# Splitting the first load of x into two column ranges and starting the first transposed groups earlier

A Trainium2 kernel in raw Bass, reviewed for correctness before it was run.

## The reference

~~~python
import math
import jax, jax.numpy as jnp
from jax import lax
import numpy as np
D_MODEL = 2048
BATCH = 1
SEQ = 256
DEPTH = 2
F32 = jnp.float32
ALPHA = (2.0 * DEPTH) ** 0.25
BETA = (8.0 * DEPTH) ** -0.25
RWKV_HEAD_DIM = 64
RWKV_DIM = D_MODEL // 2
RWKV_HEADS = RWKV_DIM // RWKV_HEAD_DIM
DECAY_LORA = 96
ICL_LORA = 96
GATE_LORA = 256
W_DECAY_SCALE = 0.606531
RWKV_GN_EPS = 64e-5
RWKV_SHIFT_COLS = 3 * RWKV_DIM + DECAY_LORA + ICL_LORA + GATE_LORA
GLA_HEADS = 4
GLA_VDIM = D_MODEL // 2
GLA_KDIM = GLA_VDIM // 2
GLA_DK = GLA_KDIM // GLA_HEADS
GLA_DV = GLA_VDIM // GLA_HEADS
GLA_GATE_LORA = 16
GLA_GATE_NORMALIZER = 16.0
GLA_CHUNK = 64
AB_IN = RWKV_SHIFT_COLS + 2 * GLA_KDIM + GLA_VDIM + GLA_GATE_LORA + GLA_VDIM
AB_OUT = RWKV_DIM + GLA_VDIM
DIFF_HEAD_DIM = 64
DIFF_V_DIM = 2 * DIFF_HEAD_DIM
DIFF_HEADS = D_MODEL // DIFF_V_DIM
DIFF_Q_DIM = DIFF_HEADS * 2 * DIFF_HEAD_DIM
DIFF_VDIM_TOT = DIFF_HEADS * DIFF_V_DIM
Q_BLOCK = 128
ROPE_THETA = 10000.0
D_FF = -(-(8 * D_MODEL) // (3 * 256)) * 256
N_EVEN = (DEPTH + 1) // 2
N_ODD = DEPTH // 2
kernel_name = "bidir_hybrid_rwkv7_gla_diffattn_deepnorm_adaln"
def _split(z, sizes):
    idx = np.cumsum(sizes)[:-1].tolist()
    return jnp.split(z, idx, axis=-1)
def _layer_norm(x, g, b, eps=1e-5):
    xf = x.astype(F32)
    mu = jnp.mean(xf, -1, keepdims=True)
    var = jnp.mean(jnp.square(xf - mu), -1, keepdims=True)
    return ((xf - mu) * lax.rsqrt(var + eps)).astype(x.dtype) * g + b
def _rms_norm(x, g, eps=1e-5):
    xf = x.astype(F32)
    return (xf * lax.rsqrt(jnp.mean(xf * xf, -1, keepdims=True) + eps)).astype(x.dtype) * g
def _l2norm(t, eps=1e-12):
    tf = t.astype(F32)
    return (tf / jnp.maximum(jnp.sqrt(jnp.sum(tf * tf, -1, keepdims=True)), eps)).astype(t.dtype)
def _centred_shift(z):
    zp = jnp.pad(z, ((0, 0), (1, 1), (0, 0)))
    return 0.5 * (zp[:, :-2] + zp[:, 2:])
def _ada(c, w, b):
    mod = jax.nn.silu(c) @ w + b
    shift, scale, gate = jnp.split(mod[:, None, :], 3, axis=-1)
    return shift, scale, gate
def _rwkv7_scan(r, w, k, v, kk, a):
    dt = r.dtype
    xs = tuple(t.astype(F32) for t in (r, w, k, v, kk, a))
    def step(S, inp):
        r_t, w_t, k_t, v_t, kk_t, a_t = inp
        sa = -jnp.einsum('dbhvk,dbhk->dbhv', S, kk_t)
        S = (S * w_t[..., None, :] + sa[..., :, None] * (kk_t * a_t)[..., None, :]
             + v_t[..., :, None] * k_t[..., None, :])
        return S, jnp.einsum('dbhvk,dbhk->dbhv', S, r_t)
    S0 = jnp.zeros(r.shape[1:] + (r.shape[-1],), F32)
    _, y = lax.scan(step, S0, xs)
    return y.astype(dt)
def _rwkv7_mixer(z, mu, w0, w_up, a0, a_up, g_up, k_k, k_a, r_k, gn_g, gn_b):
    B, T, _ = z.shape
    H, N = RWKV_HEADS, RWKV_HEAD_DIM
    z = z + (_centred_shift(z) - z) * mu
    r, k, v, wd, ad, gd = _split(z, (RWKV_DIM, RWKV_DIM, RWKV_DIM, DECAY_LORA, ICL_LORA, GATE_LORA))
    w = jnp.exp(-W_DECAY_SCALE * jax.nn.sigmoid(
        w0[:, None, None, :] + jnp.einsum('btr,drc->dbtc', jnp.tanh(wd), w_up)))
    a = jax.nn.sigmoid(a0 + ad @ a_up)
    g = jax.nn.sigmoid(gd) @ g_up
    heads = lambda t: t.reshape(t.shape[:-1] + (H, N))
    kk = _l2norm(heads(k * k_k))
    k = k * (1.0 + (a - 1.0) * k_a)
    r_h, k_h, v_h, a_h, w_h = heads(r), heads(k), heads(v), heads(a), heads(w)
    tm = lambda t: jnp.moveaxis(t, 1, 0)
    def both(t):
        t = tm(t)
        return jnp.stack([t, t[::-1]], axis=1)
    w_t = jnp.stack([tm(w_h[0]), tm(w_h[1])[::-1]], axis=1)
    y = _rwkv7_scan(both(r_h), w_t, both(k_h), both(v_h), both(kk), both(a_h))
    y = jnp.moveaxis(y[:, 0] + y[::-1, 1], 0, 1)
    y = _layer_norm(y, gn_g.reshape(H, N), gn_b.reshape(H, N), eps=RWKV_GN_EPS)
    y = y + jnp.sum(r_h * k_h * r_k, -1, keepdims=True) * v_h
    return y.reshape(B, T, RWKV_DIM) * g
def _gla_chunked(q, k, v, log_g):
    dt = v.dtype
    q, k, v, log_g = (t.astype(F32) for t in (q, k, v, log_g))
    T = q.shape[-2]
    n = T // GLA_CHUNK
    chunk = lambda t: t.reshape(t.shape[:-2] + (n, GLA_CHUNK, t.shape[-1]))
    q, k, v, log_g = chunk(q), chunk(k), chunk(v), chunk(log_g)
    b = lax.cumsum(log_g, axis=log_g.ndim - 2)
    b_last = b[..., -1:, :]
    qb = q * jnp.exp(b)
    kb = k * jnp.exp(-b)
    mask = jnp.tril(jnp.ones((GLA_CHUNK, GLA_CHUNK), bool))
    att = jnp.where(mask, jnp.einsum('...nid,...njd->...nij', qb, kb), 0.0)
    o = jnp.einsum('...nij,...njv->...niv', att, v)
    kv = jnp.einsum('...ncd,...ncv->...ndv', k * jnp.exp(b_last - b), v)
    decay = jnp.exp(b_last[..., 0, :])
    def step(S, inp):
        dec, kv_n = inp
        return S * dec[..., :, None] + kv_n, S
    S0 = jnp.zeros(kv.shape[:-3] + kv.shape[-2:], F32)
    _, S_prev = lax.scan(step, S0, (jnp.moveaxis(decay, -2, 0), jnp.moveaxis(kv, -3, 0)))
    S_prev = jnp.moveaxis(S_prev, 0, -3)
    o = o + jnp.einsum('...ncd,...ndv->...ncv', qb, S_prev)
    return o.reshape(o.shape[:-3] + (T, o.shape[-1])).astype(dt)
def _gla_mixer(q, k, v, gg, og, gate_up, gate_b, norm_g):
    B, T, _ = q.shape
    H = GLA_HEADS
    log_g = jax.nn.log_sigmoid(jnp.einsum('btr,drc->dbtc', gg, gate_up)
                               + gate_b[:, None, None, :]) / GLA_GATE_NORMALIZER
    def heads(t, dh):
        return jnp.swapaxes(t.reshape(t.shape[:-1] + (H, dh)), -3, -2)
    qh = heads(q, GLA_DK) * (GLA_DK ** -0.5)
    kh, vh, gh = heads(k, GLA_DK), heads(v, GLA_DV), heads(log_g, GLA_DK)
    flip = lambda t: t[..., ::-1, :]
    both = lambda t: jnp.stack([t, flip(t)])
    o = _gla_chunked(both(qh), both(kh), both(vh), jnp.stack([gh[0], flip(gh[1])]))
    o = o[0] + flip(o[1])
    o = _rms_norm(o, norm_g)
    o = jnp.swapaxes(o, 1, 2).reshape(B, T, GLA_VDIM)
    return o * jax.nn.silu(og)
def _mixer_ab(h, w_in, w_out, mu, w0, w_up, a0, a_up, g_up, k_k, k_a, r_k, gn_g, gn_b,
              gate_up, gate_b, norm_g):
    z = h @ w_in
    z_a, q, k, v, gg, og = _split(z, (RWKV_SHIFT_COLS, GLA_KDIM, GLA_KDIM, GLA_VDIM, GLA_GATE_LORA, GLA_VDIM))
    y_a = _rwkv7_mixer(z_a, mu, w0, w_up, a0, a_up, g_up, k_k, k_a, r_k, gn_g, gn_b)
    y_b = _gla_mixer(q, k, v, gg, og, gate_up, gate_b, norm_g)
    return jnp.concatenate([y_a, y_b], -1) @ w_out
def _rope_tables(T, d, dtype):
    inv = ROPE_THETA ** (-jnp.arange(0, d, 2, dtype=F32) / d)
    ang = jnp.arange(T, dtype=F32)[:, None] * inv[None, :]
    return jnp.cos(ang).astype(dtype), jnp.sin(ang).astype(dtype)
def _apply_rope(x, cos, sin):
    cos, sin = cos[:, None, None, :], sin[:, None, None, :]
    x1, x2 = jnp.split(x, 2, axis=-1)
    return jnp.concatenate([x1 * cos - x2 * sin, x2 * cos + x1 * sin], -1)
def _lambda_init(layer):
    return 0.8 - 0.6 * math.exp(-0.3 * layer)
def _mixer_c(h, w_in, w_out, lam_params, subln_g, lambda_init):
    B, T, _ = h.shape
    H, d = DIFF_HEADS, DIFF_HEAD_DIM
    q, k, v = _split(h @ w_in, (DIFF_Q_DIM, DIFF_Q_DIM, DIFF_VDIM_TOT))
    q = q.reshape(B, T, H, 2, d)
    k = k.reshape(B, T, H, 2, d)
    v = v.reshape(B, T, H, DIFF_V_DIM)
    cos, sin = _rope_tables(T, d, q.dtype)
    q, k = _apply_rope(q, cos, sin), _apply_rope(k, cos, sin)
    lp = lam_params.astype(F32)
    lam = jnp.exp(jnp.sum(lp[0] * lp[1])) - jnp.exp(jnp.sum(lp[2] * lp[3])) + lambda_init
    scale = d ** -0.5
    q_blocks = jnp.moveaxis(q.reshape(B, T // Q_BLOCK, Q_BLOCK, H, 2, d), 1, 0)
    def block(q_blk):
        s = jnp.einsum('bqhcd,bkhcd->bhcqk', q_blk, k, preferred_element_type=F32) * scale
        p = jax.nn.softmax(s, axis=-1)
        p = p[:, :, 0] - lam * p[:, :, 1]
        return jnp.einsum('bhqk,bkhv->bqhv', p.astype(v.dtype), v)
    o = lax.map(block, q_blocks)
    o = jnp.moveaxis(o, 0, 1).reshape(B, T, H, DIFF_V_DIM)
    o = _rms_norm(o, subln_g) * (1.0 - lambda_init)
    return o.reshape(B, T, DIFF_VDIM_TOT) @ w_out
def _swiglu(h, w_in, w_out):
    gate, up = jnp.split(h @ w_in, 2, axis=-1)
    return (jax.nn.silu(gate) * up) @ w_out
def setup_inputs(seed: int = 0) -> dict:
    key = jax.random.key(seed)
    ks = iter(jax.random.split(key, 40))
    nrm = lambda shape, s: jax.random.normal(next(ks), shape, F32) * s
    D = D_MODEL
    return {
        "x": nrm((BATCH, SEQ, D), 1.0),
        "c": nrm((BATCH, D), 1.0),
        "ada_w": nrm((DEPTH, 2, D, 3 * D), 0.2 * D ** -0.5),
        "ada_b": nrm((DEPTH, 2, 3 * D), 0.01),
        "ln_g": 1.0 + nrm((DEPTH, 2, D), 0.02),
        "ln_b": nrm((DEPTH, 2, D), 0.02),
        "ffn_w_in": nrm((DEPTH, D, 2 * D_FF), D ** -0.5),
        "ffn_w_out": nrm((DEPTH, D_FF, D), BETA * D_FF ** -0.5),
        "ab_w_in": nrm((N_EVEN, D, AB_IN), D ** -0.5),
        "ab_w_out": nrm((N_EVEN, AB_OUT, D), BETA * AB_OUT ** -0.5),
        "rwkv_mu": jax.random.uniform(next(ks), (N_EVEN, RWKV_SHIFT_COLS), F32),
        "rwkv_w0": jax.random.uniform(next(ks), (N_EVEN, 2, RWKV_DIM), F32, -4.0, 1.0),
        "rwkv_w_up": nrm((N_EVEN, 2, DECAY_LORA, RWKV_DIM), 0.1),
        "rwkv_a0": nrm((N_EVEN, RWKV_DIM), 0.5),
        "rwkv_a_up": nrm((N_EVEN, ICL_LORA, RWKV_DIM), ICL_LORA ** -0.5),
        "rwkv_g_up": nrm((N_EVEN, GATE_LORA, RWKV_DIM), GATE_LORA ** -0.5),
        "rwkv_k_k": 0.85 + nrm((N_EVEN, RWKV_DIM), 0.1),
        "rwkv_k_a": 1.0 + nrm((N_EVEN, RWKV_DIM), 0.1),
        "rwkv_r_k": nrm((N_EVEN, RWKV_HEADS, RWKV_HEAD_DIM), 0.1),
        "rwkv_gn_g": 1.0 + nrm((N_EVEN, RWKV_DIM), 0.02),
        "rwkv_gn_b": nrm((N_EVEN, RWKV_DIM), 0.02),
        "gla_gate_up": nrm((N_EVEN, 2, GLA_GATE_LORA, GLA_KDIM), GLA_GATE_LORA ** -0.5),
        "gla_gate_b": nrm((N_EVEN, 2, GLA_KDIM), 1.0),
        "gla_norm_g": 1.0 + nrm((N_EVEN, GLA_DV), 0.02),
        "diff_w_in": nrm((N_ODD, D, 2 * DIFF_Q_DIM + DIFF_VDIM_TOT), D ** -0.5),
        "diff_w_out": nrm((N_ODD, DIFF_VDIM_TOT, D), BETA * DIFF_VDIM_TOT ** -0.5),
        "diff_lambda": nrm((N_ODD, 4, DIFF_HEAD_DIM), 0.1),
        "diff_subln_g": 1.0 + nrm((N_ODD, DIFF_V_DIM), 0.02),
    }
def reference(x, c, ada_w, ada_b, ln_g, ln_b, ffn_w_in, ffn_w_out, ab_w_in, ab_w_out,
              rwkv_mu, rwkv_w0, rwkv_w_up, rwkv_a0, rwkv_a_up, rwkv_g_up, rwkv_k_k, rwkv_k_a,
              rwkv_r_k, rwkv_gn_g, rwkv_gn_b, gla_gate_up, gla_gate_b, gla_norm_g,
              diff_w_in, diff_w_out, diff_lambda, diff_subln_g):
    for i in range(DEPTH):
        j = i // 2
        shift, scale, gate = _ada(c, ada_w[i, 0], ada_b[i, 0])
        h = x * (1.0 + scale) + shift
        if i % 2 == 0:
            y = _mixer_ab(h, ab_w_in[j], ab_w_out[j], rwkv_mu[j], rwkv_w0[j], rwkv_w_up[j],
                          rwkv_a0[j], rwkv_a_up[j], rwkv_g_up[j], rwkv_k_k[j], rwkv_k_a[j],
                          rwkv_r_k[j], rwkv_gn_g[j], rwkv_gn_b[j],
                          gla_gate_up[j], gla_gate_b[j], gla_norm_g[j])
        else:
            y = _mixer_c(h, diff_w_in[j], diff_w_out[j], diff_lambda[j], diff_subln_g[j],
                         _lambda_init(i))
        x = _layer_norm(ALPHA * x + (1.0 + gate) * y, ln_g[i, 0], ln_b[i, 0])
        shift, scale, gate = _ada(c, ada_w[i, 1], ada_b[i, 1])
        h = x * (1.0 + scale) + shift
        y = _swiglu(h, ffn_w_in[i], ffn_w_out[i])
        x = _layer_norm(ALPHA * x + (1.0 + gate) * y, ln_g[i, 1], ln_b[i, 1])
    return x
_drawn_inputs = setup_inputs
def setup_inputs(seed=0):
    import zlib
    import numpy as np
    out = dict(_drawn_inputs(seed))
    spreads = {}
    factors = {'ada_b': 3.552,
     'rwkv_w_up': 4.433,
     'rwkv_k_k': 7.293,
     'rwkv_k_a': 3.36,
     'rwkv_gn_g': 8.0,
     'rwkv_gn_b': 8.0,
     'gla_gate_up': 3.569,
     'gla_norm_g': 8.0,
     'diff_subln_g': 8.0}
    for name, (base, spread) in spreads.items():
        noise = np.random.default_rng([zlib.crc32(name.encode()), seed]).standard_normal(out[name].shape)
        drawn = base * np.exp(spread * noise) if base else spread * noise
        out[name] = __import__('jax').numpy.asarray(drawn.astype(out[name].dtype))
    for name, factor in factors.items():
        out[name] = (out[name] * factor).astype(out[name].dtype)
    return out
~~~

## The kernel before

This version passed the check below.

Parts that the change does not touch are left out, as marked.

~~~python
from contextlib import ExitStack
import numpy as np
import concourse.bass as bass
from concourse import mybir
ALU = mybir.AluOpType
ACT = mybir.ActivationFunctionType
F32 = mybir.dt.float32
F32R = mybir.dt.float32r
AX_X = mybir.AxisListType.X
P = 128
D = 2048
SEQ = 256
NT = SEQ // P
KT = D // P
W = 512
UK = 4
D_FF = 5632
FG = D_FF // W
HN = 64
RW = D // 2
PAIRS = RW // P
LORA = 96
GATE = 256
Z_WD = 3 * RW
Z_AD = Z_WD + LORA
Z_GD = Z_AD + LORA
Z_Q = Z_GD + GATE
GH = 4
DK = 128
DV = 256
Z_K = Z_Q + GH * DK
Z_V = Z_K + GH * DK
Z_GG = Z_V + GH * DV
GLORA = 16
Z_OG = Z_GG + GLORA
Z = Z_OG + GH * DV
ABC = -(-Z // W)
CH = 64
NCH = SEQ // CH
NU = 2 * NCH
LEVELS = 5
HB = 32
DH = 16
ALPHA = (2.0 * 2) ** 0.25
DECAY = 0.606531
LAMBDA_INIT = 0.8 - 0.6 * float(np.exp(-0.3))
EPS = 1e-5
GN_EPS = 64e-5
T_LN_G, T_LN_B = 0, 64
T_MU, T_W0, T_A0, T_KK, T_KA, T_RK, T_GNG, T_GNB = 128, 156, 172, 180, 188, 196, 204, 212
T_GB, T_NG, T_SUB, T_C = 220, 228, 230, 231
T_ADA = 247
T_N = T_ADA + 192
TABS = (0, 128, 247, 343, 439)
C_ID, C_ONES, C_HEADS, C_SCORE, C_GLA, C_LEVEL, C_RESET, C_COS, C_SIN = (
    0, 128, 256, 384, 640, 896, 896 + 2 * CH + 8 * HB, 896 + 2 * CH + 8 * HB + SEQ, 896 + 2 * CH + 8 * HB + SEQ + 64)
C_I2 = C_SIN + 64
C_FOLD = C_I2 + CH
C_OWN = C_FOLD + P
C_N = C_OWN + CH
# ... lines 61 to 94 left out
def build_trunk(nc, x_in, c_in, ada_w, ada_b, ln_g, ln_b, ffn_w_in, ffn_w_out, ab_w_in, ab_w_out,
# ... lines 96 to 98 left out
    with ExitStack() as ctx:
        def sb(name, shape, dt=F32, stack=ctx):
            return stack.enter_context(nc.sbuf_tensor("s_" + name, shape, dt))
        def sem(name):
            return ctx.enter_context(nc.semaphore(name))
# ... lines 104 to 161 left out
        R_GB = sb("R_GB", [P, 2, NU, P], stack=r2)
        R_AT = sb("R_AT", [P, 2, NU, 2, CH], stack=r2)
        R_VV = sb("R_VV", [P, 2, NCH, CH], stack=r2)
        R_D = sb("R_D", [P, NU, CH], stack=r2)
        R_C0 = sb("R_C0", [P, NU, CH], stack=r2)
        R_W = sb("R_W", [P, NU, HB], stack=r2)
        R_V = sb("R_V", [P, NU, HB], stack=r2)
        R_Q = sb("R_Q", [P, NU, HB], stack=r2)
        R_WF = sb("R_WF", [P, NU, CH], stack=r2)
        R_U = sb("R_U", [P, NU, CH], stack=r2)
        R_S = sb("R_S", [P, NCH - 1, 2, CH], stack=r2)
        R_X = sb("R_X", [P, 2, CH], stack=r2)
# ... lines 174 to 200 left out
        L_S = adawf[:, 1024:2560].rearrange("p (d c n) -> p d c n", d=2, n=DV)
# ... lines 202 to 209 left out
        R_KR = rawf[:, 0:3 * NU * P].rearrange("p (b u n) -> p b u n", b=3, n=P)
        R_GA = rawf[:, 3 * NU * P:6 * NU * P].rearrange("p (b u n) -> p b u n", b=3, n=P)
        R_up = rawf[:, 6 * NU * P:6 * NU * P + 5 * P].rearrange("p (a n) -> p a n", n=P)
        R_lora = xf[:, 4:8]
        R_AB = [xf[:, 8 + 4 * b:12 + 4 * b].rearrange("p k (u s n) -> p (k u) s n", s=2, n=CH) for b in range(2)]
# ... lines 215 to 218 left out
        pa = ctx.enter_context(nc.psum_tensor("pa", [P, 2, W], F32))
        pb = ctx.enter_context(nc.psum_tensor("pb", [P, 2, W], F32))
        py = ctx.enter_context(nc.psum_tensor("py", [P, 2, W], F32))
        pt = ctx.enter_context(nc.psum_tensor("pt", [P, 2, W], F32))
# ... lines 223 to 249 left out
        PA_SKIP = {0: 0, C_DIFF: C_DIFF - (17 + FG)}
        BLOCKS = ((0, 0), (1, 0), (0, 1), (1, 1), (2, 0), (0, 2), (1, 2), (2, 1), (0, 3), (1, 3), (2, 2), (2, 3))
        TURNED = tuple(b for b, (j, g) in enumerate(BLOCKS) if j < 2)
        HEAD_AT = (10, 12, 14, 16, 18, 20, 22, 24, 30, 32, 34, 36, 42, 43, 44, 45)
        PAIR_AT = (19, 24, 31, 36, 43, 44, 47, 48)
        PAIR_SOON = 4
        PART_AT = (7, 9, 11, 13, 15, 17, 19, 21, 23, 25, 27, 28, 29, 30, 31, 33)
        UNITS = 4 * len(BLOCKS)
        OUT_UNITS = ((0, 0), (0, 1), (0, 2), (1, 0), (1, 1), (1, 2), (0, 3), (1, 3),
                     (2, 0), (2, 1), (2, 2), (2, 3), (3, 0), (3, 1), (3, 2), (3, 3))
        OUT_GATE, OUT_LOAD = 53, 53
# ... lines 261 to 266 left out
        JOBS = (0, 4)
        LORA_BLOCK = Z_WD // W
        BLOCK_ORDER = (ABC - 1, LORA_BLOCK, *(c for c in range(ABC - 1) if c != LORA_BLOCK))
        FIRST_UNITS = 4 * ABC
        QK = KT // 4
        JOB_STEPS = 1 + len(JOBS) * 17
        EARLY = sorted([(ABC * s + 2 + i, s + 1, i) for s in range(3) for i in range(8)]
                       + [(q, 4, i) for i, q in enumerate((13, 14, 24, 26, 27, 37, 39, 40))]
                       + [(q, 5, i) for i, q in enumerate((43, 44, 45, 46, 48, 49, 50, 51))])
        EARLY_AT = [q for q, g, i in EARLY]
        EARLY_IN = [sum(32 if g < 4 else 16 for q, g, i in EARLY[slot::2]) for slot in range(2)]
        ROW_LOADS = 32
        ROWS_IN = {-2: 2, -1: 2, 0: 4, 1: 4, 2: 4, 3: 2, 4: 4, 5: 4, 6: 4, 7: 2}
        PART_STEPS = JOB_STEPS + 2 * len(EARLY) - 48
        PART_IN = [n + 16 * (ROW_LOADS // 2) - 16 * 24 for n in EARLY_IN]
        FIRST_JOBS = len(JOBS) + 5 - 3
        const_in = sem("const_in")
        rows_zero = sem("rows_zero")
        rows_in = sem("rows_in")
        x_in_sem = sem("x_in_sem")
        tab_turned = sem("tab_turned")
        tab_copied = sem("tab_copied")
# ... lines 289 to 464 left out
        def high(act, c, s, width=W):
            act.wait_ge(raw_in[s], c * 16 + (16 * len(JOBS) + 16))
            act.wait_ge(unit_done, c * 4 + s + 1)
            act.activation(wh[:, s % 2, :, 0:width], raw[:, s, :, 0:width], ACT.Copy).then_inc(hi_done, 1)
        def low(dve, c, s, width=W):
            dve.wait_ge(hi_done, c * 4 + s + 1)
            dve.tensor_tensor(wl[:, s % 2, :, 0:width], raw[:, s, :, 0:width],
# ... lines 472 to 499 left out
        def part_step(dve, u, half, slot, k, taken=None, frm=None):
            frm = adaw[:, slot] if frm is None else frm
            dve.wait_ge(wide_in[slot], half * 16 + (PART_IN[slot] + 16))
            if isinstance(k, int) and k == 0:
                if taken is not None:
                    dve.wait_ge(ada_cols, FIRST_JOBS + taken)
                dve.tensor_scalar(wide[:], frm, silu_c[:, 0:1], None, ALU.mult).then_inc(ada_step, 1)
# ... lines 507 to 522 left out
        def early_cols(pe, g, bank=None):
            bank = pt[:, 1] if bank is None else bank
            last = max(n for n in range(len(EARLY)) if EARLY[n][1] == g)
            pe.wait_ge(ada_step, JOB_STEPS + 2 * last + 2)
# ... lines 527 to 538 left out
        def half_store(dve, g, bank=None):
            bank = pt[:, 1] if bank is None else bank
            at = 32 + (g - 4) * 8
            dve.wait_ge(ada_cols, len(JOBS) + g)
# ... lines 543 to 584 left out
        def fold_cols(pe, g, n, bank=None):
            bank = pt[:, 1] if bank is None else bank
            pe.wait_ge(fold_ready, n)
            pe.wait_ge(ada_out, g + FIRST_JOBS)
            pe.matmul(bank[:, 0:64], cst[:, C_FOLD:C_FOLD + P], folded[:], start=True, stop=True).then_inc(ada_cols, 1)
        def fold_store(dve, g, bank=None):
            bank = pt[:, 1] if bank is None else bank
            dve.wait_ge(ada_cols, g + (FIRST_JOBS + 1))
            for b in range(4):
# ... lines 594 to 597 left out
        def cond_cols(pe, j, first=False, bank=None):
            pe.wait_ge(ada_step, j * 17 + 18)
            if not first:
                pe.wait_ge(ada_out, j)
            bank = pt[:, 1] if bank is None else bank
            for m in range(4):
                mm = pe.matmul(bank[:, m:m + 1], asum[:, m * P:(m + 1) * P], ones[:, 0:1], start=(m == 0),
                               stop=True, skip_group_check=True)
            mm.then_inc(ada_cols, 1)
        def cond_store(dve, j, bank=None):
            bank = pt[:, 1] if bank is None else bank
            at = JOBS[j] * 4
            dve.wait_ge(ada_cols, j + 1)
            dve.tensor_tensor(ada_flat[:, at:at + 4], bank[:, 0:4], tab[:, T_ADA + at:T_ADA + at + 4],
                              ALU.add).then_inc(ada_out, 1)
        def multiply(pe, c, s, lhs, bank, width=W, start=True, stop=True, tile0=None, k0=None,
                     free=None, groups=None, first=None, mid=None):
            if first is None:
                pe.wait_ge(lo_done, c * 4 + s + 5)
            hi, lo = lhs
            for i in range(NT):
                if free is not None:
                    pe.wait_ge(free[0], free[1] * 2 + 1 + i)
                for k in range(UK):
                    if first is not None and i == 0 and k == 0:
                        pe.wait_ge(lo_first, first)
                    if first is not None and i == 0 and k == 2:
                        pe.wait_ge(lo_done, c * 4 + s + 5)
                    if groups is not None and i == 0 and k % 2 == 0:
                        pe.wait_ge(h_lo, groups + k // 2 + 1)
                    kk = (k0 if k0 is not None else UK * s) + k
                    a_hi, a_lo = hi[:, kk, i * P:(i + 1) * P], lo[:, kk, i * P:(i + 1) * P]
                    w_hi, w_lo = wh[:, s % 2, k, 0:width], wl[:, s % 2, k, 0:width]
# ... lines 631 to 633 left out
                    mm = pe.matmul(o, a_lo, w_hi, start=False, stop=stop and k == UK - 1)
                if i == 0 and tile0 is not None:
                    mm.then_inc(tile0, 1)
                if i == 0 and mid is not None:
                    mid()
            mm.then_inc(unit_done, 1)
        def project(pe, c, n, lhs, done, free, bank, width=W, call=None, between=None, ready=None, mid=None):
            for s in range(4):
                if ready is not None:
                    pe.wait_ge(ready, 2 * s + 2)
                multiply(pe, c, s, lhs, bank, width, start=(s == 0), stop=(s == 3), tile0=done if s == 3 else None,
                         free=(free, n) if s == 0 else None, groups=None if call is None else 8 * call + 2 * s,
                         first=call if s == 0 else None, mid=None if mid is None else lambda s=s: mid(s))
                if between is not None:
                    between(s)
        def turn_bank(call, g):
            return (py, pb, pt)[g % 3] if call else pb if g == 1 else (py, pt)[g % 2]
        def turn_pe(pe, call, groups):
            for g in groups:
# ... lines 653 to 659 left out
                for j in range(2):
                    for i in range(NT):
                        mm = pe.transpose(turn_bank(call, g)[:, j, i * P:(i + 1) * P],
                                          xt[:, i, (2 * g + j) * P:(2 * g + j + 1) * P], ident)
                mm.then_inc(tr_done, 1)
        def turn_project(pe, call, c, n):
            turn_pe(pe, call, range(0, 3))
            project(pe, c, n, (hth, htl), pa_done, pa_free, pa, call=call,
                    mid=lambda s: turn_pe(pe, call, (range(3, 4), range(4, 6), range(6, 8), ())[s]))
        def turn_act(act, call, c, groups=range(0, 8)):
            shift = small[:, 16:32] if call else ada[:, 0, 0:16]
            for g in groups:
# ... lines 672 to 680 left out
                act.activation(hth[:, k], src, ACT.Identity, scale=small[:, k:k + 1], bias=shift[:, k:k + 1])
                act.wait_ge(h_scaled, n + 1)
                act.activation(hth[:, k - 1], htmp[:, g % 2, 0], ACT.Copy).then_inc(h_hi, 1)
                if g == 3 and call:
                    high(act, c, 2)
                if g == 5 and call:
                    high(act, c, 3)
        def factors_dve(dve, sub):
            dve.tensor_scalar(small[:, 0:16], ada[:, sub, 16:32], 1.0, None, ALU.add)
            dve.drain()
            if sub:
                g, b = T_LN_G + 16 * (sub - 1), T_LN_B + 16 * (sub - 1)
                dve.tensor_tensor(small[:, 16:32], small[:, 0:16], tab[:, b:b + 16], ALU.mult)
                dve.drain()
                dve.tensor_tensor(small[:, 16:32], small[:, 16:32], ada[:, sub, 0:16], ALU.add)
                dve.tensor_tensor(small[:, 0:16], small[:, 0:16], tab[:, g:g + 16], ALU.mult)
                dve.drain()
        def first_factors(dve, s):
            dve.drain()
            dve.tensor_scalar(small[:, QK * s:QK * s + QK], ada[:, 0, KT + QK * s:KT + QK * s + QK], 1.0, None, ALU.add)
            dve.drain()
        def turn_dve(dve, call, c, part=None):
            shift = small[:, 16:32] if call else ada[:, 0, 0:16]
            def normal(q):
                if q == 0:
                    dve.wait_ge(end_rstd, call)
                cols = slice(q * W, (q + 1) * W)
                for i in range(NT):
                    ins = dve.tensor_scalar(xt[:, i, cols], xt[:, i, cols], small[:, 88 + 2 * i:89 + 2 * i],
                                            small[:, 38 + i:39 + i], ALU.subtract, ALU.mult)
                ins.then_inc(x_ready, 1)
            def scaled(g):
                k = 2 * g
                dve.wait_ge(tr_done, call * 8 + g + 1)
                if g >= 2:
                    dve.wait_ge(h_lo, call * 8 + g - 1)
                dve.tensor_scalar(htmp[:, g % 2, 0], turn_bank(call, g)[:, 0, 0:SEQ], small[:, k:k + 1], shift[:, k:k + 1],
                                  ALU.mult, ALU.add).then_inc(h_scaled, 1)
            def lower(g):
                dve.wait_ge(h_hi, call * 8 + g + 1)
                dve.tensor_tensor(htl[:, 2 * g:2 * g + 2, :], htmp[:, g % 2],
                                  hth[:, 2 * g:2 * g + 2, :].bitcast(F32), ALU.subtract).then_inc(h_lo, 1)
            def two_groups(g):
                scaled(g)
                scaled(g + 1)
                lower(g)
                lower(g + 1)
            if part is not None:
                two_groups(2 * part)
                return
            normal(0)
            normal(1)
            scaled(0)
            low_first(dve, c, 0)
            lower(0)
            scaled(1)
            low_first(dve, c, 1)
            lower(1)
            for g in (2, 4, 6):
                if g == 4:
                    normal(2)
                    normal(3)
                if g > 2:
                    low(dve, c, g // 2)
                scaled(g)
                lower(g)
                if g == 2:
                    low(dve, c, 1)
                scaled(g + 1)
                lower(g + 1)
# ... lines 751 to 782 left out
        def end_block(dve, n, q):
# ... lines 784 to 792 left out
            for i in range(NT):
                dve.scalar_tensor_tensor(xt[:, i, cols], xt[:, i, cols], ALPHA, ysum[:, i, cols], ALU.mult, ALU.add)
            dve.drain()
            for i in range(NT):
                dve.bn_stats(stats[:, i, q], xt[:, i, cols])
        def end_last(dve, i, bank, free, scale):
            cols = slice(3 * W, 4 * W)
            dve.tensor_tensor(ysum[:, i, cols], bank, gate_bc[:, cols], ALU.mult).then_inc(free, 1)
            dve.drain()
            dve.scalar_tensor_tensor(xt[:, i, cols], xt[:, i, cols], scale, ysum[:, i, cols], ALU.mult, ALU.add)
            dve.drain()
            dve.bn_stats(stats[:, i, 3], xt[:, i, cols])
        def end_dve(dve, n):
            dve.drain()
# ... lines 807 to 814 left out
        def end_norm(pool, n):
            pool.wait_ge(end_var, n + 1)
            pool.tensor_tensor(small[:, 38:40], small[:, 34:36], small[:, 95:96].to_broadcast((P, NT)),
                               ALU.pow).then_inc(end_rstd, 1)
        def end_pool(pool, n, between=None):
            pool.wait_ge(ln_in, n * 32 + 32)
            quarters = [(i, slice(q * W, (q + 1) * W)) for q in range(4) for i in range(NT)]
            for m, (i, cols) in enumerate(quarters):
                if m == 0:
                    pool.wait_ge(h_lo, 8 * n + (12 if between is not None else 16))
                    pool.sem_inc(passed, 1)
                elif between is not None and m in (4, 6):
                    pool.wait_ge(h_lo, 8 * n + 10 + m)
                    pool.sem_inc(passed, 1)
                pool.tensor_tensor(xt[:, i, cols], xt[:, i, cols], lng[:, cols], ALU.mult)
            pool.drain()
            if between is not None:
                for i, cols in quarters[4:8]:
                    pool.tensor_tensor(xt[:, i, cols], xt[:, i, cols], lnb[:, cols], ALU.add)
                pool.drain().then_inc(x_partly, 1)
                between()
                quarters = quarters[0:4]
            for i, cols in quarters:
                pool.tensor_tensor(xt[:, i, cols], xt[:, i, cols], lnb[:, cols], ALU.add)
            pool.drain().then_inc(x_scaled, 1)
        def out_sp(sp, c0, wv, first=0):
# ... lines 841 to 844 left out
            end_load(act, n)
            for q in range(4):
                for s in range(4):
                    if q or s >= ahead:
                        high(act, c0 + q, s)
                    if q and s == 0:
                        bank = pa if q > 1 else py
                        act.wait_ge(pa_done, n0 + q)
                        act.activation(ysum[:, 0, (q - 1) * W:q * W], bank[:, 0], ACT.Copy).then_inc(pa_free, 1)
                        act.wait_ge(unit_done, (c0 + q) * 4 + 2)
                        act.activation(ysum[:, 1, (q - 1) * W:q * W], bank[:, 1], ACT.Copy).then_inc(pa_free, 1)
                    g = 4 * q + s - 3
                    if 0 <= g < 4:
                        gate_act(act, n, g, pb[:, g % 2])
        def out_dve(dve, c0, n0, n, ahead=0):
            for q in range(4):
                for s in range(4):
                    if q or s >= ahead:
                        low(dve, c0 + q, s)
                    if q and s == 2:
                        if n == 0:
                            dve.wait_ge(x_in_sem, 32)
                        dve.wait_ge(pa_free, 2 + 2 * (n0 + q))
                        end_block(dve, n, q - 1)
            dve.wait_ge(pa_done, n0 + 4)
            end_last(dve, 0, pa[:, 0], pa_free, ALPHA)
            dve.wait_ge(unit_done, (c0 + 4) * 4 + 2)
            end_last(dve, 1, pa[:, 1], pa_free, ALPHA)
        def out_pe(pe, c0, n0, n, last):
            for q in range(4):
                for s in range(4):
                    if q == 0 and s == 0:
                        continue
                    if q == 0:
                        pe.wait_ge(split_lo, 2 * s + 2)
                    multiply(pe, c0 + q, s, (hth, htl), pa if q else py, start=(s == 0), stop=(s == 3),
                             tile0=pa_done if s == 3 else None, free=(pa_free, n0 + q) if s == 0 and q > 1 else None,
                             mid=last if (q, s) == (0, 1) else None)
                    if (q, s) == (0, 2):
                        pe.wait_ge(head_done, GH)
                    if 0 <= 4 * q + s - 1 < 4:
                        gate_pe(pe, n, 4 * q + s - 1, pb[:, (s - 1) % 2])
        def rotate(pool, b, half):
# ... lines 888 to 964 left out
        def ffn_dve(dve, c0, f, u0, n_end, p0):
# ... lines 966 to 987 left out
            for n in range(4, 8):
                low(dve, c0 + n // 4, n % 4)
            low(dve, c0 + 2, 0)
            product(0, c0, f)
            product(1, c0, f)
            lower(f)
            dve.wait_ge(ysum_zero, 1 if f == 0 else 2)
            def step(g, pair=None, odd=0, last=False):
# ... lines 996 to 999 left out
                for n in range(1, 8):
                    low(dve, c + n // 4, n % 4)
                    if pair is not None:
                        part(n - 1)
                low(dve, c + 2, 0)
                product(0, c, g + f)
                product(1, c, g + f)
                for q in range(1, 4):
                    low(dve, c + 2, q)
                    add(c + 2, q - 1, g * 4 + (u0 - 4 + q - 1))
                    if q < 3 and pair is not None and not odd:
                        part(6 + q)
                    if q == 2 and last:
# ... lines 1013 to 1015 left out
                    if q == 3 and odd and not last:
                        fold_sum(dve)
                low(dve, c + 3, 0)
                add(c + 2, 3, g * 4 + (u0 - 1))
                if last:
# ... lines 1021 to 1036 left out
            for q in range(1, 4):
                low(dve, c0 + 32, q)
                add(c0 + 32, q - 1, u0 + 40 + q - 1)
                end_block(dve, n_end, q - 1)
# ... lines 1041 to 1044 left out
            for i in range(NT):
                dve.scalar_tensor_tensor(xt[:, i, cols], xt[:, i, cols], ALPHA, ysum[:, i, cols], ALU.mult, ALU.add)
            dve.drain()
            dve.wait_ge(py_done, u0 + 44)
# ... lines 1049 to 1051 left out
        def ffn_pe(pe, c0, f, u0, n, p0):
            def turn(g):
# ... lines 1054 to 1059 left out
                mm.then_inc(gu_turned, 1)
            def output(c, u, g, lhs=(guh, gul), between=None):
                pe.wait_ge(gul_ready, g + 1)
                for q in range(4):
                    multiply(pe, c, q, lhs, py, tile0=py_done, k0=0, free=(py_free, u + q))
                    if between is not None:
                        between(q)
            turn_project(pe, n, c0, n_of[f])
            project(pe, c0 + 1, f, (hth, htl), pb_done, pb_free, pb)
            turn(f)
            def step(g, last=None):
# ... lines 1071 to 1073 left out
                project(pe, c + 1, g + f, (hth, htl), pb_done, pb_free, pb)
                output(c + 2, g * 4 + (u0 - 4), g + (f - 1), between=last)
                if last is None:
                    turn(g + f)
            def last(q):
# ... lines 1079 to 1100 left out
        LASTW = Z - (ABC - 1) * W
# ... lines 1102 to 1109 left out
            yield T_MU + 24, rwkv_mu[0:1, Z_WD:Z_AD]
            yield T_MU + 25, rwkv_mu[0:1, Z_AD:Z_GD]
            yield T_MU + 26, rwkv_mu[0, Z_GD:Z_Q].rearrange("(k p) -> k p", p=P)
            yield T_W0, rwkv_w0[0].rearrange("a (k p) -> (a k) p", p=P)
            yield T_A0, rwkv_a0[0].rearrange("(k p) -> k p", p=P)
            yield T_KK, rwkv_k_k[0].rearrange("(k p) -> k p", p=P)
            yield T_KA, rwkv_k_a[0].rearrange("(k p) -> k p", p=P)
            yield T_RK, rwkv_r_k[0].rearrange("(k h) n -> k (h n)", h=2)
            yield T_GNG, rwkv_gn_g[0].rearrange("(k p) -> k p", p=P)
            yield T_GNB, rwkv_gn_b[0].rearrange("(k p) -> k p", p=P)
            yield T_GB, gla_gate_b[0].rearrange("a (k p) -> (a k) p", p=P)
            yield T_NG, gla_norm_g[0].rearrange("(k p) -> k p", p=P)
            yield T_SUB, diff_subln_g[0:1, :]
            ab = ada_b.rearrange("a b (k p) -> (a b k) p", p=P)
            yield T_ADA, ab[0:96]
            yield T_ADA + 96, ab[96:192]
        @block.sync
        def _(sp):
            for j, job in enumerate(JOBS):
                for s in range(4):
                    load_first(sp, j, s, cond[0, job, s])
            sp.dma_start(xt[:], x_in[0].rearrange("(i p) d -> p i d", p=P)).then_inc(x_in_sem, 16)
            for q in range(FIRST_UNITS):
                c, s = block_of(q)
                if q < 4:
                    sp.wait_ge(ada_step, len(JOBS) * 17 + (4 * q - 12))
                load_unit(sp, q // 4, q % 4, ab_w[s, :, :, c * W:c * W + width_of(c)], width_of(c), first=q < 4)
                if q == 4:
                    sp.dma_start(cst[:, C_HEADS:C_N], consts[:, C_HEADS:C_N]).then_inc(const_in, 16)
                for n in range(len(EARLY)):
                    if q == (min(EARLY_AT[n - 2] + 3, FIRST_UNITS - 1) if n >= 2 else n + 1):
                        early_load(sp, n)
            for b in range(ROW_LOADS):
                if b == ROW_LOADS - 1:
                    sp.wait_ge(rk_turned, PAIRS)
                    sp.dma_start(L_up[0:GLORA], gla_gate_up[0].rearrange("a r n -> r a n")).then_inc(gla_in, 16)
                row_load(sp, b)
            ab_wo = ab_w_out[0].rearrange("(s i p) n -> s p i n", p=P, i=UK)
            sp.wait_ge(tail_done, PAIRS)
            for s in range(4):
                load_unit(sp, 13, s, ab_wo[s, :, :, 0:W])
            out_sp(sp, 13, ab_wo, first=1)
            ffn_sp(sp, C_FFN0, 0, 48, 5)
            dw = diff_w_in[0].rearrange("(s i p) n -> s p i n", p=P, i=UK)
            for u in range(48):
                j, g = BLOCKS[u // 4]
                load_unit(sp, u // 4 + C_DIFF, u % 4, dw[u % 4, :, :, j * D + g * W:j * D + (g + 1) * W])
                if u - 3 in PART_AT:
                    k = PART_AT.index(u - 3)
# ... lines 1159 to 1169 left out
            for half in range(2):
                for i in range(NT):
                    sp.wait_ge(out_ready, 2 * half + i + 1)
                    cols = slice(half * D // 2, (half + 1) * D // 2)
                    sp.dma_start(out_v[:, i, cols], xt[:, i, cols]).then_inc(out_sem, 16)
            sp.wait_ge(out_sem, 64)
        @block.gpsimd
        def _(pool):
# ... lines 1178 to 1233 left out
            def norm(m):
# ... lines 1235 to 1240 left out
                pool.tensor_tensor(s[:, :, 18:20], s[:, :, 22:24], s[:, :, 12:14], ALU.mult).then_inc(at_rstd, 1)
            def turned_block(b, between=None):
                pool.wait_ge(pa_free, 2 + 2 * (17 + FG + b + 1))
                pool.sem_inc(passed, 1)
                rotate(pool, b, 0)
                if between is not None:
                    norm(between)
                rotate(pool, b, 1)
            end_pool(pool, 1, between=lambda: (turned_block(0), turned_block(1)))
            turned_block(2)
            turned_block(3)
            norm(0)
            turned_block(5, between=1)
            turned_block(6)
            norm(2)
            turned_block(8, between=3)
            turned_block(9)
            for m in range(4, DH // 2):
                norm(m)
            end_norm(pool, 2)
            end_pool(pool, 2)
            pool.memset(ysum[:], 0.0).then_inc(ysum_zero, 1)
            end_norm(pool, 3)
        @block.scalar
        def _(act):
            act.dma_start(cst[:, 0:C_HEADS], consts[:, 0:C_HEADS]).then_inc(const_in, 16)
            act.dma_start(rows[0:KT, 4], c_in[0].rearrange("(k p) -> k p", p=P)).then_inc(const_in, 16)
            act.wait_ge(rows_zero, 1)
            for n, (col, src) in enumerate(vectors()):
                if n == 6:
                    act.wait_ge(tab_turned, 1)
                    act.activation(silu_c[:], pa[:, 1, 0:KT], ACT.Silu).then_inc(silu_ready, 1)
                tile = max(i for i in range(4) if TABS[i] <= col)
                r = col - TABS[tile]
                act.dma_start(rows[r:r + src.shape[0], tile, 0:src.shape[1]], src).then_inc(rows_in, 16)
            act.wait_ge(tab_turned, 2)
            act.activation(tab[:], pa[:, 0, 0:T_N], ACT.Copy).then_inc(tab_copied, 1)
            high(act, 0, 0)
            high(act, 0, 1)
            turn_act(act, 0, 0, range(0, 2))
            def rounded(q):
                high(act, q // 4, q % 4, width_of(block_of(q)[0]))
            w_up_v = rwkv_w_up[0].rearrange("a r n -> r a n")
            g_up_v = rwkv_g_up[0].rearrange("(i p) n -> p i n", p=P)
            def load_up(n):
                if n:
                    act.wait_ge(up_done, 2 * n)
                else:
                    act.wait_ge(lo_done, FIRST_UNITS + 4)
                act.dma_start(R_up[0:LORA, 0:2, :], w_up_v[:, :, n * P:(n + 1) * P]).then_inc(up_in, 16)
                act.dma_start(R_up[0:LORA, 2, :], rwkv_a_up[0][:, n * P:(n + 1) * P]).then_inc(up_in, 16)
                act.dma_start(R_up[:, 3:5, :], g_up_v[:, :, n * P:(n + 1) * P]).then_inc(up_in, 16)
            def first_bank(q):
                return (pa, pb)[q % 2]
            def front_part(q):
                c = block_of(q)[0]
                return z[:, 0, c * W:c * W + width_of(c)], first_bank(q)[:, 0, 0:width_of(c)]
            for q in range(FIRST_UNITS):
                c, s = block_of(q)
                if q % ABC == ABC - 2 and s < 3:
                    turn_act(act, 0, 0, range(2 * s + 2, 2 * s + 4))
                if q == FIRST_UNITS - 1:
                    load_up(0)
# ... lines 1304 to 1586 left out
            act.wait_ge(split_lo, 8)
            act.dma_start(xt[:], x_in[0].rearrange("(i p) d -> p i d", p=P)).then_inc(x_in_sem, 16)
            out_act(act, 13, 13, 0, ahead=4)
            high(act, C_FFN0, 0)
            high(act, C_FFN0, 1)
            turn_act(act, 1, C_FFN0)
            ffn_act(act, C_FFN0, 0, 17, 1)
            high(act, C_DIFF, 0)
            high(act, C_DIFF, 1)
            turn_act(act, 2, C_DIFF)
            act.wait_ge(x_ready, 8)
            act.dma_start(A_lam[0:1, 0:256], diff_lambda.rearrange("a b n -> a (b n)")).then_inc(lam_in, 16)
# ... lines 1599 to 1683 left out
                    evicted(b, 0)
                if o in (6, 7, 11):
                    out_evicted({6: 0, 7: 1, 11: 2}[o], 0)
            high(act, C_FFN1, 0)
            high(act, C_FFN1, 1)
            turn_act(act, 3, C_FFN1)
            ffn_act(act, C_FFN1, FG, n_of[FG], 3)
        @block.vector
        def _(dve):
            dve.sem_inc(lo_done, 4)
            dve.sem_inc(ada_step, 1)
            dve.wait_ge(silu_ready, 1)
            for j in range(len(JOBS)):
                cond_unit(dve, j, 0)
                cond_unit(dve, j, 1)
                if j:
                    dve.wait_ge(tab_copied, 1)
                    cond_store(dve, j - 1)
                cond_unit(dve, j, 2)
                cond_unit(dve, j, 3)
                cond_sum(dve, j, first=j == 0)
            low(dve, 0, 0)
            cond_store(dve, len(JOBS) - 1)
            first_factors(dve, 0)
            turn_dve(dve, 0, 0, part=0)
            def summed(q):
                c = block_of(q)[0]
                cols = slice(c * W, c * W + width_of(c))
                dve.wait_ge(unit_done, q + 3)
                dve.wait_ge(z1_out, min(q - ABC + 1, ABC))
                dve.tensor_tensor(z[:, 1, cols], z[:, 1, cols], (pa, pb)[q % 2][:, 1, 0:width_of(c)],
                                  ALU.add).then_inc(z1_summed, 1)
            def lora_mix():
                dve.wait_ge(lora_padded, 1)
                for lo, hi, n in ((0, 2, LORA), (2, 4, P)):
                    dve.tensor_tensor(R_lora[0:n, lo:hi], R_pad[0:n, lo:hi, 0:SEQ], R_pad[0:n, lo:hi, 2:2 + SEQ], ALU.add)
                dve.drain()
                for j in range(4):
                    n = LORA if j < 2 else P
                    dve.tensor_scalar(R_lora[0:n, j], R_lora[0:n, j], hmu[0:n, 24 + j:25 + j], None, ALU.mult)
                dve.drain()
                for j in range(4):
                    n = LORA if j < 2 else P
                    ins = dve.scalar_tensor_tensor(R_lora[0:n, j], R_pad[0:n, j, 1:1 + SEQ], omu[0:n, 24 + j:25 + j],
                                                   R_lora[0:n, j], ALU.mult, ALU.add)
                ins.then_inc(lora_mixed, 1)
                dve.drain().then_inc(lora_ready, 1)
            for q in range(FIRST_UNITS):
                s, m = divmod(q, ABC)
                if q:
                    low(dve, q // 4, q % 4, width_of(block_of(q)[0]))
                if q - 2 >= ABC:
                    summed(q - 2)
# ... lines 1737 to 1739 left out
                if s < 3 and m == ABC - 1:
                    turn_dve(dve, 0, 0, part=s + 1)
                if q == 43:
                    half_store(dve, 4)
# ... lines 1744 to 2038 left out
            states(3)
            low(dve, 13, 0)
            gated(2)
            split_low(2)
            split_low(3)
            low(dve, 13, 1)
            split_low(4)
            split_low(5)
            gated(3)
            split_low(6)
            low(dve, 13, 2)
            split_low(7)
            low(dve, 13, 3)
            out_dve(dve, 13, 13, 0, ahead=4)
            end_dve(dve, 0)
            turn_dve(dve, 1, C_FFN0)
            ffn_dve(dve, C_FFN0, 0, 0, 1, 48)
            end_dve(dve, 1)
            turn_dve(dve, 2, C_DIFF)
            def lam_products():
                dve.wait_ge(lam_in, 16)
# ... lines 2060 to 2120 left out
            for w in range(3, UNITS + 16):
# ... lines 2122 to 2134 left out
                if o < 15:
                    low(dve, C_DIFF + (w + 1) // 4 if o < -1 else C_OUT1 + (o + 1) // 4, (w + 1) % 4)
                if w - 3 in PAIR_AT[0:PAIR_SOON]:
                    normed(PAIR_AT.index(w - 3))
# ... lines 2139 to 2189 left out
        def _(pe):
# ... lines 2191 to 2200 left out
            cond_cols(pe, 1)
            pe.wait_ge(x_in_sem, 16)
            turn_pe(pe, 0, range(0, 2))
            def first_unit(q):
# ... lines 2205 to 2791 left out
INPUTS = ["x", "c", "ada_w", "ada_b", "ln_g", "ln_b", "ffn_w_in", "ffn_w_out", "ab_w_in", "ab_w_out",
# ... lines 2793 to 2795 left out
def kernel(**inputs):
# ... lines 2797 to 2800 left out
    for name in INPUTS:
        a = np.ascontiguousarray(inputs[name])
        arrays[f"in_{name}"] = a
        args.append(nc.dram_tensor(f"in_{name}", a.shape, mybir.dt.from_np(a.dtype), kind="ExternalInput").ap())
    arrays["in_constants"] = constants()
    args.append(nc.dram_tensor("in_constants", (P, C_N), F32, kind="ExternalInput").ap())
    out = nc.dram_tensor("out_0", (1, SEQ, D), F32, kind="ExternalOutput").ap()
# ... lines 2808 to 2811 left out
~~~

## The change

The change shortens the start of the kernel. Only the first 512 columns of x, which the first two transpose groups need, are loaded ahead of the weight units. The other 1536 columns follow after the fourth unit's load. ScalarE turns groups 0 and 1 before it rounds unit 1, and VectorE scales both groups before it makes unit 0's low part, so the first matmul's operands are ready sooner. The later wait for the reload of x is raised to count the extra transfer.

~~~diff
--- before.py
+++ after.py
@@ -698,9 +698,9 @@
         def first_factors(dve, s):
             dve.drain()
             dve.tensor_scalar(small[:, QK * s:QK * s + QK], ada[:, 0, KT + QK * s:KT + QK * s + QK], 1.0, None, ALU.add)
             dve.drain()
-        def turn_dve(dve, call, c, part=None):
+        def turn_dve(dve, call, c, part=None, between=None):
             shift = small[:, 16:32] if call else ada[:, 0, 0:16]
             def normal(q):
                 if q == 0:
                     dve.wait_ge(end_rstd, call)
@@ -722,8 +722,10 @@
                                   hth[:, 2 * g:2 * g + 2, :].bitcast(F32), ALU.subtract).then_inc(h_lo, 1)
             def two_groups(g):
                 scaled(g)
                 scaled(g + 1)
+                if between is not None:
+                    between()
                 lower(g)
                 lower(g + 1)
             if part is not None:
                 two_groups(2 * part)
@@ -862,9 +864,9 @@
                     if q or s >= ahead:
                         low(dve, c0 + q, s)
                     if q and s == 2:
                         if n == 0:
-                            dve.wait_ge(x_in_sem, 32)
+                            dve.wait_ge(x_in_sem, 48)
                         dve.wait_ge(pa_free, 2 + 2 * (n0 + q))
                         end_block(dve, n, q - 1)
             dve.wait_ge(pa_done, n0 + 4)
             end_last(dve, 0, pa[:, 0], pa_free, ALPHA)
@@ -1127,14 +1129,17 @@
         def _(sp):
             for j, job in enumerate(JOBS):
                 for s in range(4):
                     load_first(sp, j, s, cond[0, job, s])
-            sp.dma_start(xt[:], x_in[0].rearrange("(i p) d -> p i d", p=P)).then_inc(x_in_sem, 16)
+            x_v = x_in[0].rearrange("(i p) d -> p i d", p=P)
+            sp.dma_start(xt[:, :, 0:W], x_v[:, :, 0:W]).then_inc(x_in_sem, 16)
             for q in range(FIRST_UNITS):
                 c, s = block_of(q)
                 if q < 4:
                     sp.wait_ge(ada_step, len(JOBS) * 17 + (4 * q - 12))
                 load_unit(sp, q // 4, q % 4, ab_w[s, :, :, c * W:c * W + width_of(c)], width_of(c), first=q < 4)
+                if q == 3:
+                    sp.dma_start(xt[:, :, W:D], x_v[:, :, W:D]).then_inc(x_in_sem, 16)
                 if q == 4:
                     sp.dma_start(cst[:, C_HEADS:C_N], consts[:, C_HEADS:C_N]).then_inc(const_in, 16)
                 for n in range(len(EARLY)):
                     if q == (min(EARLY_AT[n - 2] + 3, FIRST_UNITS - 1) if n >= 2 else n + 1):
@@ -1275,10 +1280,10 @@
                 act.dma_start(rows[r:r + src.shape[0], tile, 0:src.shape[1]], src).then_inc(rows_in, 16)
             act.wait_ge(tab_turned, 2)
             act.activation(tab[:], pa[:, 0, 0:T_N], ACT.Copy).then_inc(tab_copied, 1)
             high(act, 0, 0)
+            turn_act(act, 0, 0, range(0, 2))
             high(act, 0, 1)
-            turn_act(act, 0, 0, range(0, 2))
             def rounded(q):
                 high(act, q // 4, q % 4, width_of(block_of(q)[0]))
             w_up_v = rwkv_w_up[0].rearrange("a r n -> r a n")
             g_up_v = rwkv_g_up[0].rearrange("(i p) n -> p i n", p=P)
@@ -1701,12 +1706,11 @@
                     cond_store(dve, j - 1)
                 cond_unit(dve, j, 2)
                 cond_unit(dve, j, 3)
                 cond_sum(dve, j, first=j == 0)
-            low(dve, 0, 0)
             cond_store(dve, len(JOBS) - 1)
             first_factors(dve, 0)
-            turn_dve(dve, 0, 0, part=0)
+            turn_dve(dve, 0, 0, part=0, between=lambda: low(dve, 0, 0))
             def summed(q):
                 c = block_of(q)[0]
                 cols = slice(c * W, c * W + width_of(c))
                 dve.wait_ge(unit_done, q + 3)
~~~

## The check

The check is the build for the chip, then a run in the instruction-level simulator with its race detector on. The run must end, and the outputs must be finite and agree with the reference within bounds. The ways it can end:

A. it passes
B. a data race: two accesses to the same memory (SBUF, PSUM or DRAM) that nothing orders, a PSUM bank conflict among them
C. a semaphore race: a wait that different increments can meet, or an increment or clear that is not ordered with a wait and can change what the wait sees
D. deadlock or hang: instructions wait on each other for ever, whether the build finds the cycle, the simulator stops, or the run times out
E. NaN or inf turns up in an output or on the way
F. wrong values: finite, but they differ from the reference by more than the check allows
G. a read of memory that was never written or still holds another tile's data, or an access out of bounds
H. the build refuses the kernel: no space, an operand or instruction that the hardware rules do not allow, or a check of the builder such as low-precision accumulation
I. the chip stops the program with an error

## The review, before the run

**The split x load (least trusted).** Before, one DMA filled all of `xt`, and `pe.wait_ge(x_in_sem, 16)` covered every later transpose of call 0. Now `x_in_sem` reaches 16 from `xt[:, :, 0:W]`, 32 from `xt[:, :, W:D]`, and 48 from ScalarE's reload.

`turn_pe` reads `xt[:, i, (2 * g + j) * P:(2 * g + j + 1) * P]`. Groups 0 and 1 read columns 0 to 511, exactly the first part. Groups 2 to 7 read columns 512 to 2047, which the second DMA writes. The diff has no hunk in the TensorE block, so the only visible wait there for x is still 16. An unshown old wait for 32 cannot cover call 0. In the old kernel 32 was reached only by ScalarE's reload after `split_lo` 8, so such a wait would have hung.

**Could something else order the second part?** ABC is 13. ScalarE turns groups 2 and 3 at q = 11, long after the second DMA is issued behind unit 3, so the data has almost certainly landed and the values would be right.

The available chain is indirect. TensorE waits on `lo_done`, VectorE on `hi_done`, and ScalarE on `raw_in[s]` of units 4 and later, whose DMAs are issued from SP after the x tail. That proves those unit loads landed, not the x tail. The Trainium skill, "DMA: Bandwidth & Descriptors", says completion is not FIFO per issuing engine and that only a DMA's own full increment shows that its data landed. Nothing shown before group 2 waits for `x_in_sem` 32. The write of `xt[:, :, W:D]` and the transposes' reads are therefore unordered unless the detector treats the SP queue as in-order.

**The same semaphore with two transfers in flight.** SP issues the tail after `ada_step` 34 (`len(JOBS) * 17 + (4 * q - 12)` at q = 3). TensorE reaches its x wait after `cond_cols(pe, 1)`, which needs 35. Nothing orders TensorE's wait before the tail's issue, nor the first part's completion before it. Increments of both DMAs may be mixed into the first 16. This could be reported as a semaphore race, or as a data race on groups 0 and 1.

**The reload.** 16 + 16 + 16 = 48, and `dve.wait_ge(x_in_sem, 48)` matches. Leaving 32 there would have let VectorE pass before the reload. Safe.

**ScalarE order.** `high(act, 0, 0)` still precedes the turn, so `low(dve, 0, 0)` finds `hi_done` at 1. `high(act, 0, 1)` moves after the turn. Its consumer `low` at q = 1 comes after part 0 on VectorE. Safe.

**VectorE order and deadlock.** The sequence is `scaled(0)`, `scaled(1)`, `low(0, 0)`, `lower(0)`, `lower(1)`. Both `h_scaled` increments come before VectorE waits for `h_hi`, so ScalarE can finish both groups. `scaled` needs only `tr_done`, which needs only the first x part. `lo_done` goes from its seed of 4 to 5 as before. No cycle found.

**Buffers and banks.** `htmp[:, g % 2]` gives groups 0 and 1 separate halves. `turn_bank` puts them in `py` and `pb`, while `cond_cols` uses `pt[:, 1]` by default. `first_factors` still drains before and after writing `small`. `low` writes only `wl`. Safe.

**Shapes and bounds.** Both DMAs have matching [128, 2, 512] and [128, 2, 1536] patterns that together cover `xt`. No arithmetic, dtype or allocation changes, so numerics, build rules and NaN are not at risk if the data has landed.

The place that deserves the least trust is TensorE's unchanged x wait, set against the columns groups 2 to 7 read. The likely finding is a race between the tail DMA's write and a transpose's read.

A 0.24, B 0.43, C 0.25, D 0.02, E 0.01, F 0.02, G 0.02, H 0.005, I 0.005

Forecast: B

## The result

The version failed with a semaphore race.

~~~text
SemaphoreRace: PE (I-7474) waits for semaphore $103 x_in_sem >= 16, which can be met by SP (I-64) (incremented it to 16) and also by SP (I-77) (incremented it to 32): on hardware the wait may pass after either.
~~~

## The repair

A later version passed the same check. Against the failing version:

~~~diff
--- before.py
+++ after.py
@@ -859,19 +859,19 @@
                     if 0 <= g < 4:
                         gate_act(act, n, g, pb[:, g % 2])
         def out_dve(dve, c0, n0, n, ahead=0):
             for q in range(4):
                 for s in range(4):
                     if q or s >= ahead:
                         low(dve, c0 + q, s)
                     if q and s == 2:
                         if n == 0:
-                            dve.wait_ge(x_in_sem, 48)
+                            dve.wait_ge(x_in_sem, 32)
                         dve.wait_ge(pa_free, 2 + 2 * (n0 + q))
                         end_block(dve, n, q - 1)
             dve.wait_ge(pa_done, n0 + 4)
             end_last(dve, 0, pa[:, 0], pa_free, ALPHA)
             dve.wait_ge(unit_done, (c0 + 4) * 4 + 2)
             end_last(dve, 1, pa[:, 1], pa_free, ALPHA)
         def out_pe(pe, c0, n0, n, last):
             for q in range(4):
                 for s in range(4):
@@ -1132,19 +1132,19 @@
                     load_first(sp, j, s, cond[0, job, s])
             x_v = x_in[0].rearrange("(i p) d -> p i d", p=P)
             sp.dma_start(xt[:, :, 0:W], x_v[:, :, 0:W]).then_inc(x_in_sem, 16)
             for q in range(FIRST_UNITS):
                 c, s = block_of(q)
                 if q < 4:
                     sp.wait_ge(ada_step, len(JOBS) * 17 + (4 * q - 12))
                 load_unit(sp, q // 4, q % 4, ab_w[s, :, :, c * W:c * W + width_of(c)], width_of(c), first=q < 4)
                 if q == 3:
-                    sp.dma_start(xt[:, :, W:D], x_v[:, :, W:D]).then_inc(x_in_sem, 16)
+                    sp.dma_start(xt[:, :, W:D], x_v[:, :, W:D]).then_inc(rows_in, 16)
                 if q == 4:
                     sp.dma_start(cst[:, C_HEADS:C_N], consts[:, C_HEADS:C_N]).then_inc(const_in, 16)
                 for n in range(len(EARLY)):
                     if q == (min(EARLY_AT[n - 2] + 3, FIRST_UNITS - 1) if n >= 2 else n + 1):
                         early_load(sp, n)
             for b in range(ROW_LOADS):
                 if b == ROW_LOADS - 1:
                     sp.wait_ge(rk_turned, PAIRS)
                     sp.dma_start(L_up[0:GLORA], gla_gate_up[0].rearrange("a r n -> r a n")).then_inc(gla_in, 16)
~~~

## Which parts matter

Each of these was run through the same check:

- only the part of the repair at lines 868 to 868 (from `dve.wait_ge(x_in_sem, 48)`) of the failing version: failed with a semaphore race, as before
- only the part of the repair at lines 1141 to 1141 (from `sp.dma_start(xt[:, :, W:D], x_v[:, :, W:D]).then_inc(x_in_sem, 16)`) of the failing version: deadlocked ("DeadlockException: Deadlock detected! / simulate(): machine quiescent with 43 timeline(s) still parked — deadlock: /   core 0 I-13513: parked on DeviceAcquire { device: Engine { engine: PE, component: WAIT_STAGE }, role: OTHER, parts: DeviceParts { mask: 65535, mode: 0 } }")

## Why

**The fault.** The old kernel loaded all of `xt` with one DMA, so `x_in_sem` could reach 16 in only one way. The change issues two DMAs that both end in `.then_inc(x_in_sem, 16)`: `xt[:, :, 0:W]` after the first loads, and `xt[:, :, W:D]` at q == 3. The wait `pe.wait_ge(x_in_sem, 16)` was left as it was.

**The order of events.** SP holds the q == 3 load, and so the tail behind it, until `ada_step` reaches len(JOBS) * 17 + (4 * 3 - 12) = 34. TensorE reaches its x wait after `cond_cols(pe, 1)`, which waits for `ada_step` 1 * 17 + 18 = 35. So the tail may be issued before TensorE even begins to wait. No SP line shown before the tail waits for `x_in_sem`, so nothing shown makes the first part land before the tail starts. Both increments are open while a wait for 16 is pending. That is the message: `x_in_sem >= 16` can be met by SP (I-64), which took it to 16, and by SP (I-77), which took it to 32.

**What the repair does.** It moves the tail's increment to `rows_in` and puts `dve.wait_ge(x_in_sem, 48)` back to 32. The only other increment of `x_in_sem` shown is then ScalarE's reload, issued after `act.wait_ge(split_lo, 8)`, as in the earlier passing kernel. The wait for 16 has one possible source again, so the named race is removed and not merely hidden.

**Which lines count.** The runs of parts show that both lines are needed. With only the wait at 32, the tail still increments `x_in_sem` and the same race is reported. With only the tail moved, `x_in_sem` ends at 16 + 16 = 32. VectorE's wait for 48 in `out_dve` stands at q == 1, s == 2. The last increment it could get is the reload, which ScalarE issues ahead of `out_act`. No later increment is shown, so VectorE would stop there. The printed message names a parked TensorE instruction. TensorE depends on VectorE through `lo_done`, which fits, but that instruction's place in the code is not shown. The reordering of `turn_act` and `high`, and the `between` hook, stay in the version that passed, so they have no part in the fault.

**Why `rows_in` can take it.** `dve.wait_ge(tab_copied, 1)` stands before `cond_unit(dve, j, 2)` for j = 1. At four steps per `cond_unit`, `ada_step` 34 is not reached until after it. The four steps are inferred from the totals, since that body is left out. By then `tab_turned` has reached 2, so the table's rows have been used. The lines that wait on `rows_in` are left out. That no wait is made ambiguous rests on the passing run.

**What is not settled.** The repair adds no wait for the tail before groups 2 to 7 read columns 512 to 2047. The check accepted that order. Later unit loads on SP, reached through `raw_in`, `hi_done` and `lo_done`, may supply it, but the TensorE lines that would show this are left out. A semaphore of the tail's own, with a TensorE wait before group 2, would make the order explicit (not run).

## On a chip

It could do harm: the Trainium skill, "DMA: Bandwidth & Descriptors", says that when two DMAs in flight share a semaphore, the later one's early engine completions can fill the count, with stale reads observed on trn2. Here TensorE could transpose some partitions of columns 0 to 511 before they landed. The four unit loads queued between the two transfers make this unlikely in time, but no line shown rules it out.

## The review in hindsight

The review named the cause and chose another letter. Under "The same semaphore with two transfers in flight" it compared 34 with 35, saw that nothing orders the first part's completion before the tail's issue, and said that increments of both DMAs may be mixed into the first 16. That is the tool's finding, and every line of it was in view. It gave C 0.25.

It ranked B higher because "Nothing shown before group 2 waits for `x_in_sem` 32". That observation holds, and the review gave a sound reason why no unshown wait for 32 could cover call 0. The step from it to "therefore unordered" depended on whether another chain orders the reads, and the TensorE lines that would show one are left out, so it could only be a conjecture. The repaired version passes with no wait added for the tail, so the check did not count those reads as a data race.

One step of the argument was also too strong: "only a DMA's own full increment shows that its data landed". The cited page says each engine's semaphore write lands after every earlier write from that engine, and its counterexample is a later DMA on a single engine. The tail has 128 partitions outermost on both sides, which by that page's rule means all 16 engines. If a later load also uses all 16, its full count would by that sentence cover the tail too. This is an inference: the ordering the page offers a kernel author is still a wait on the first DMA's own completion semaphore. A complete suspicion in visible lines deserved more weight than one that needed hidden lines.

## What to carry to other kernels

When one DMA is split in two, look at every wait on its semaphore. If the second part can be issued before the wait for the first has passed, and nothing makes the first part land before the second is issued, a shared counter below their total no longer says which part landed. Give the second part another semaphore, and check that semaphore's own waits in the same way, or order its issue after that wait. Either way, check that every reader of the second part is ordered after its full count. Then recount every later threshold on the old semaphore: here a wait left at 48 with only 32 to come ended in deadlock.
